# A change to a kernel

A Trainium2 kernel in raw Bass. Each change is traced through the code before it is run; then its result is given, and at the end why.

## The inputs

From the reference program:

~~~python
D_MODEL = 1024
BATCH = 1
SEQ = 512
DEPTH = 1
CHUNK = 64
N_LEFT_CHUNKS = 8
BAND = (N_LEFT_CHUNKS + 1) * CHUNK
A_HEADS = 8
A_HEAD_DIM = 64
A_WIDTH = A_HEADS * A_HEAD_DIM
REL_CLIP = 256
B_HEADS = 8
B_HEAD_DIM = 64
B_WIDTH = B_HEADS * B_HEAD_DIM
IDX_HEADS = 8
IDX_DIM = 32
TOPK_MAX = 256
Q_BLOCK = 128
ROPE_THETA = 500000.0
ROT_DIM_B = B_HEAD_DIM // 4
ROT_DIM_IDX = IDX_DIM // 4
EPS = 1e-6
NEG = -1e30
SPLIT_SIZES = (
    A_WIDTH, A_WIDTH, A_WIDTH, A_WIDTH,
    B_WIDTH, B_HEAD_DIM, B_HEAD_DIM, B_WIDTH,
    IDX_HEADS * IDX_DIM, IDX_DIM, IDX_HEADS,
    D_MODEL, D_MODEL,
)
IN_WIDTH = sum(SPLIT_SIZES)
DEPTH_2 = 2
N_MIXERS = 2
N_A_LAYERS = (DEPTH_2 + 1) // 2
N_B_LAYERS = DEPTH_2 // 2
HG_HEADS = 6
HG_KDIM = 128
HG_VDIM = 128
HG_CHUNK = 64
HG_F = HG_HEADS * HG_KDIM
HG_V = HG_HEADS * HG_VDIM
MLA_HEADS = 6
MLA_Q_LORA = 384
MLA_KV_LORA = 256
MLA_NOPE = 128
MLA_ROPE = 64
MLA_QK = MLA_NOPE + MLA_ROPE
MLA_VDIM = 128
ROPE_THETA_2 = 10000.0
MIX_W = 768
def setup_inputs(seed=0):
    out = dict(first_inputs(seed))
    for name, value in second_inputs(seed + 1).items():
        if name != "x":
            out[name + "_2"] = value
    return out
def setup_inputs(seed=0):
    import zlib
    import numpy as np
    out = dict(_drawn_inputs(seed))
    spreads = {}
    factors = {'norm_gain': 3.452,
     'b_merge': 8.0,
     'rel_bias': 5.569,
     'mix_norm_g_2': 3.402,
     'ffn_norm_g_2': 2.84,
     'mem_norm_g_2': 8.0,
     'mem_q_norm_g_2': 8.0,
     'mem_k_norm_g_2': 8.0,
     'conv_b_2': 2.913,
     'hg_lb_logits_2': 2.902,
     'hg_out_norm_g_2': 4.622,
     'mla_qa_norm_g_2': 8.0,
     'mla_kva_norm_g_2': 8.0,
     'mla_q_norm_g_2': 8.0,
     'mla_k_norm_g_2': 8.0}
    for name, (base, spread) in spreads.items():
        noise = np.random.default_rng([zlib.crc32(name.encode()), seed]).standard_normal(out[name].shape)
        drawn = base * np.exp(spread * noise) if base else spread * noise
        out[name] = __import__('jax').numpy.asarray(drawn.astype(out[name].dtype))
    for name, factor in factors.items():
        out[name] = (out[name] * factor).astype(out[name].dtype)
    return out
~~~

## The kernel

This version passes the check below. Parts that the changes do not touch are left out, as marked.

~~~python
from contextlib import ExitStack
import numpy as np
import concourse.bass as bass
from concourse import mybir
F32 = mybir.dt.float32
F32R = mybir.dt.float32r
I32 = mybir.dt.int32
I8 = mybir.dt.int8
ALU = mybir.AluOpType
ACT = mybir.ActivationFunctionType
P = 128
TOK = 512
NT = TOK // P
D = 1024
KD = D // P
# ... lines 16 to 21 left out
DH = 64
# ... lines 23 to 26 left out
HG = 6
LEVELS = [64, 32, 16, 8, 4, 2, 1]
MLH = 6
FF = 22
# ... lines 31 to 36 left out
for _name, _n in (("norm_gain", KD), ("final_gain", KD), ("mix0", KD), ("mix1", KD), ("ffn0", KD),
                  ("ffn1", KD), ("mem0", KD), ("mem1", KD), ("bm0", KD), ("bm1", KD), ("mq0", 1),
                  ("mq1", 1), ("mk0", 1), ("mk1", 1), ("lb", 3 * HG), ("onorm", 1), ("qa", 3),
                  ("kva", 2), ("qn", 2), ("kn", 2), ("inv", 1), ("eps", 3)):
    _col(_name, _n)
NCOL = sum(c for _, c in COLS.values())
class Job:
# ... lines 44 to 60 stand in the diff
        add(f"qa{k}", 1, 1, KD, "act")
    for k in range(4):
# ... lines 63 to 78 left out
    for k in range(HG):
        add(f"hf{k}", 1, 1, KD, "act")
    for k in range(HG):
        add(f"hq{k}", 1, 1, KD, "act")
# ... lines 83 to 91 stand in the diff
        for k in range(FF):
            add(f"ua{l}_{k}", 1, 1, KD, "dve")
            add(f"ub{l}_{k}", 1, 1, KD, "dve")
# ... lines 95 to 100 stand in the diff
        add(f"ckv{k}", 1, 1, KD, "act")
# ... lines 102 to 108 left out
    add("ukn0", 1, 4, 2, "act")
# ... lines 110 to 118 stand in the diff
XLB = {0: 0, 1: KD, 3: 3 * KD, 4: 4 * KD, 5: 5 * KD, 6: 6 * KD}
def plan_heads():
    plan, idx, groups = {}, 0, {}
    for group, names, parts, m, nt in (("mk", [f"mk{l}{k}" for l in range(2) for k in range(2)], 1, 2, MEM // P),
# ... lines 123 to 131 left out
                plan[name] = (len(plan), list(range(idx + parts * a, idx + parts * a + parts)))
        idx = plan[names[-1]][1][-1] + 1
    return plan, groups
HEADS, GROUPS = plan_heads()
XTB = XLB
_t1 = 6.28125
_t2 = float(np.round((2 * np.pi - _t1) * 2 ** 20) / 2 ** 20)
TURN = (_t1, _t2, float(2 * np.pi - _t1 - _t2))
HALFTURN = 3.1415925
ROUND = 12582912.0
def build(nc, stream, xt_in, memt_in, pars, convp, consts, rope_tabs, toep, masks8, resets, cz_in, pos_in, out):
    with ExitStack() as ctx:
        BASE = 16512
        KB = 1024
        def at(name, shape, kb, dt=F32):
            return nc.alloc_sbuf_tensor_at(name, shape, dt, offset=BASE + int(kb * KB))
        def bank(name):
            return ctx.enter_context(nc.psum_tensor(name, [P, TOK], F32))
        def sem(name):
            return ctx.enter_context(nc.semaphore(name))
        X = at("X", [P, KD, TOK], 0)
# ... lines 153 to 163 left out
        SB = at("SB", [P, 2, TOK], 90)
        PB = at("PB", [P, 3, TOK], 94)
        PT = at("PT", [P, 2, TOK], 100)
        SQ = at("SQ", [P, 2, TOK], 104)
        RS = at("RS", [P, TOK], 108)
        TMP = at("TMP", [P, 2, TOK], 110)
# ... lines 170 to 174 left out
        A0 = 115
# ... lines 176 to 192 left out
        ZA = at("ZA", [P, KD, TOK], A0 + 71)
# ... lines 194 to 200 left out
        MKT = [at(f"MKT{l}", [P, 2, MEM], A0 + 84 + 4 * l) for l in range(2)]
        MVT = [at(f"MVT{l}", [P, 2, MEM], A0 + 86 + 4 * l) for l in range(2)]
        YH = at("YH", [P, KD, TOK], A0 + 0, F32R)
        YL = at("YL", [P, KD, TOK], A0 + 16, F32R)
        HK = at("HK", [P, HG, TOK], A0 + 0)
        HB = at("HB", [P, HG, TOK], A0 + 16)
        HQ = at("HQ", [P, HG, TOK], A0 + 32)
# ... lines 208 to 215 stand in the diff
        KX2 = at("KX2", [P, 3, P], A0 + 80)
# ... lines 217 to 235 left out
        SINM = at("SINM", [P, TOK], A0 + 82)
# ... lines 237 to 242 stand in the diff
        OB = bank("OB")
        RB = [TB, OB]
        RH = [RS, SB[:, 1, :]]
        SUMS_AT = {"mk": (SC[0], 0), "qm0": (TB, 0), "ho": (TB, 16), "cq": (SC[0], 0), "ckv": (SC[0], 4),
# ... lines 247 to 259 left out
        act_emptied = sem("act_emptied")
        dve_emptied = sem("dve_emptied")
# ... lines 262 to 266 left out
        hg_in = sem("hg_in")
# ... lines 268 to 306 left out
        lv_x = sem("lv_x")
        lv_w = sem("lv_w")
        lv_mm = sem("lv_mm")
        lv_cp = sem("lv_cp")
# ... lines 311 to 325 left out
        hg_silu = sem("hg_silu")
# ... lines 327 to 332 stand in the diff
                    for e in range(2):
                        r = slice(DH * e, DH * e + DH)
                        w = P * (i + 1)
                        h = 2 * p + e
                        yield dict(qk=[(QA[r, p, P * i:P * i + P], KA[r, p, 0:w])], w=w,
                                   bias=TP[:, p % 2, e, TOK - w:TOK],
                                   v=[VA[:, s, DH * h:DH * h + DH] for s in range(i + 1)],
                                   bank=OUT2[p % 2], o=OUT2[p % 2][r, P * i:P * i + P], first=(i == 0 and e == 0), last=(i == NT - 1 and e == 1),
                                   kind="a", grp=p)
        def steps_b():
            for p in range(4):
                for i in range(NT):
                    for e in range(2):
# ... lines 346 to 348 left out
                        yield dict(qk=[(QB[r, p, P * i:P * i + P], KBT[r, 0:w])], w=w,
                                   bias=CHB if i == 0 else MB[:, off:off + w],
                                   v=[VB[:, s, :] for s in range(i + 1)],
                                   bank=OUT2[p % 2], o=OUT2[p % 2][r, P * i:P * i + P], first=(i == 0 and e == 0), last=(i == NT - 1 and e == 1),
                                   kind="b", grp=p)
        def steps_m(l):
            q = QM if l == 0 else QM1
            for p in range(2):
                for i in range(NT):
                    for e in range(2):
                        r = slice(DH * e, DH * e + DH)
                        h = 2 * p + e
                        yield dict(qk=[(q[r, p, P * i:P * i + P], MKT[l][r, p, :])], w=MEM,
                                   bias=CZ[:, 0:MEM],
                                   v=[MVT[l][:, s, DH * h:DH * h + DH] for s in range(2)],
                                   bank=OB, o=OB[r, P * i:P * i + P], first=(i == 0 and e == 0), last=(i == NT - 1 and e == 1),
                                   kind=f"m{l}", grp=p)
        def steps_l():
            for h in range(MLH):
                r = slice(DH * (h % 2), DH * (h % 2) + DH)
                for i in range(NT):
                    w = P * (i + 1)
                    yield dict(qk=[(QN[:, h, P * i:P * i + P], KN[:, h, 0:w]),
# ... lines 372 to 374 left out
                               bank=OUT2[h % 2], o=OUT2[h % 2][:, P * i:P * i + P], first=(i == 0), last=(i == NT - 1),
# ... lines 376 to 389 left out
        def _(sp):
# ... lines 391 to 403 left out
            for m in range(KD):
                sp.wait_ge(dve_emptied, EMPTIED[JOBS[f"dn1{m}"].banks[0]][1])
                sp.dma_start(out[m], X[:, m, :]).then_inc(out_done, 16)
            sp.wait_ge(out_done, 16 * KD)
        @block.gpsimd
        def _(pool):
# ... lines 410 to 427 left out
            for h in range(HG):
                b = HB[:, h, :]
# ... lines 430 to 438 stand in the diff
                        ev = e.rearrange("p (n s m) -> p n s m", s=2, m=m)
                        ref = bv[:, :, 0, m - 1:m].broadcast_to([P, TOK // (2 * m), m])
                        nc.gpsimd.tensor_tensor(ev[:, :, 1, :], bv[:, :, 1, :], ref, ALU.subtract)
                        nc.gpsimd.tensor_tensor(ev[:, :, 0, :], ref, bv[:, :, 0, :], ALU.subtract).then_inc(lv_e, 1)
                    else:
                        bv = b.rearrange("p (n m) -> p n m", m=P)
                        nc.gpsimd.tensor_tensor(e.rearrange("p (n m) -> p n m", m=P),
                                                bv[:, :, P - 1:P].broadcast_to([P, NT, P]), bv, ALU.subtract).then_inc(lv_e, 1)
# ... lines 447 to 449 left out
            lows(s0 + 9, NSLAB)
        @block.tensor
# ... lines 452 to 459 stand in the diff
                    pass
            def feature_tiles(name, hi, lo, n=TOK, xready=None, inputs=None):
# ... lines 462 to 468 stand in the diff
                    if k % 8 == 0:
                        pe.wait_ge(lo_done, sl + 1)
                    if xready is not None:
# ... lines 472 to 483 left out
            def packed_tiles(name, operands):
                job = JOBS[name]
                sl = job.slabs[0]
                s = sl % SPLIT
# ... lines 488 to 494 stand in the diff
                        mm(o, WH[:, s, c], hi(k), start=(k == 0), stop=False)
                        mm(o, WH[:, s, c], lo(k), start=False, stop=False)
                        last = mm(o, WL[:, s, c], hi(k), start=False, stop=(k == job.kts - 1))
# ... lines 498 to 503 left out
            def token_tiles(name, hi, lo, n, tiles=NT, xready=None):
                job = JOBS[name]
                per = job.kts // len(job.slabs)
                for j, sl in enumerate(job.slabs):
                    pe.wait_ge(lo_done, sl + 1)
                    s = sl % SPLIT
                    for kk in range(per):
                        k = j * per + kk
                        if xready is not None:
                            pe.wait_ge(xl_done, xready + k + 1)
# ... lines 514 to 520 stand in the diff
                            last = mm(o, hi(k)[:, ts], WL[:, s, c], start=False, stop=(k == job.kts - 1))
                        if kk == per - 1:
# ... lines 523 to 539 left out
            def norm_sum(q, n=TOK):
                pe.wait_ge(acc_done, ACC[q] + (KD - 1 if q in SQB else 1))
                sum_cols(SC[0], PB[:, 0 if q in SQB else 2, 0:n], ONES[:, 0:1]).then_inc(ss_done, 1)
# ... lines 543 to 583 left out
            def emptied(name):
                return act_emptied, EMPTIED[JOBS[name].banks[-1]][1]
# ... lines 586 to 600 left out
            def head_spread(name, bank_=None):
                q = HEADS[name][0]
                pe.wait_ge(hs_bc, q + 1)
                if q >= 2 and name[:2] != "ho":
                    pe.wait_ge(hs_done, q - 1)
                group = name[:2] if name[:2] in GROUPS else name[:3] if name[:3] in GROUPS else name
                n = P * GROUPS[group][3]
                src = HB[:, int(name[2]), :] if group == "ho" else (RS, RESET)[q % 2] if group == "qm0" else RH[q % 2]
                spread(bank_ if bank_ is not None else (SC[1], OB)[q % 2], src[:, 0:n]).then_inc(hs_rb, 1)
# ... lines 610 to 614 left out
            pe.wait_ge(*emptied("vbiw"))
# ... lines 616 to 645 left out
            for k in range(KD):
                feature_job(f"za{k}", xh, xl)
                if k >= 4:
                    rotate(k, ROTB, QB[:, k - 4, :], emptied(f"qb{k - 4}"))
            pe.wait_ge(roped, 8)
# ... lines 651 to 657 stand in the diff
                    pe.wait_ge(o_out, 8)
# ... lines 659 to 697 left out
            pe.wait_ge(*emptied("hv1"))
            for h in range(HG):
                for l in range(10):
                    if h == 1 and l in (0, 1):
# ... lines 702 to 710 stand in the diff
                    pe.wait_ge(lv_w, n + 1)
# ... lines 712 to 718 stand in the diff
                        for a, (j, i) in enumerate(((0, 1), (1, 2), (2, 3))):
                            mm(o[:, P * a:P * a + P], KX[:, P * j:P * j + P], QX[:, P * i:P * i + P], start=True, stop=True)
                        last = mm(o[:, 3 * P:4 * P], KX2[:, 0, :], QX[:, 2 * P:3 * P], start=True, stop=True)
# ... lines 722 to 732 left out
                pe.wait_ge(lv_cp, n)
# ... lines 734 to 742 left out
            def head_spreads():
                pe.wait_ge(*emptied("hg5"))
                for h in range(HG):
                    if h >= 4:
# ... lines 747 to 752 stand in the diff
            attention(segments["m0"], (hs_std, HEADS["ho5"][0] + 1), head_spreads())
            def tail(l, hi, lo, ni, inputs):
# ... lines 755 to 757 left out
                norm_sum(ni)
# ... lines 759 to 765 stand in the diff
                        pe.wait_ge(lo_done, it * 4 + (s0 + j + 1))
# ... lines 767 to 773 stand in the diff
                            mm(o, WH[:, s, c], xl(k), start=False, stop=False)
                            last = mm(o, WL[:, s, c], xh(k), start=False, stop=(k == KD - 1))
# ... lines 776 to 786 stand in the diff
                            if k % 8 == 0:
# ... lines 788 to 874 left out
            pe.wait_ge(*emptied("uv1"))
# ... lines 876 to 879 left out
        def _(act):
            A = nc.scalar.activation
            split_next = [0]
            def high(n, turn=0, turns=0):
# ... lines 884 to 886 left out
                A(WH[:, n % SPLIT, :], RAW[:, n % RING, :], ACT.Copy).then_inc(hi_done, 1)
# ... lines 888 to 891 left out
            def job_ready(name):
                split_past(name)
# ... lines 894 to 900 stand in the diff
                    if k >= 3:
                        act.wait_ge(acc_done, ACC[ni] + k - 2)
                    A(SQ[:, k % 2, 0:n] if k else PB[:, 0, 0:n], src(k), ACT.Square).then_inc(sq_done, 1)
            def norm_std(ni, n=TOK):
# ... lines 905 to 907 left out
                A(NR[:, 0:n // P, 0], SC[0][:, 0:n // P], ACT.Sqrt, scale=1.0 / D, bias=col("eps")).then_inc(std_done, 1)
            def norm_high(ni, n=TOK, halves=None):
                for l, base in halves or ((0, XTB[ni]),):
                    for k in range(KD):
# ... lines 912 to 914 left out
                        A(XH[:, k, n * l:n * l + n], TMP[:, k % 2, 0:n], ACT.Copy).then_inc(xh_done, 1)
# ... lines 916 to 918 left out
            def head_square(idx, src, n=TOK):
# ... lines 920 to 925 left out
                A(square_at(idx)[:, 0:n], src, ACT.Square).then_inc(hs_sq, 1)
# ... lines 927 to 937 left out
            def attention(seg, after=None):
                n = len(seg)
                for k in range(n + 2):
                    if k >= 2:
# ... lines 942 to 946 left out
                        A(PT[:, g % 2, 0:s["w"]], TB[:, 0:s["w"]], ACT.Copy).then_inc(pt_done, 1)
# ... lines 948 to 957 left out
            for k in range(1, KD, 2):
                act.dma_start(X[:, k, :], xt_in[k]).then_inc(x_in[k], 16)
            act.dma_start(PAR[:, :], pars).then_inc(consts_in, 16)
            act.dma_start(CONST[:, :, :], consts).then_inc(consts_in, 16)
            norm_squares(0, lambda k: X[:, k, :], lambda k: act.wait_ge(x_in[k], 16))
# ... lines 963 to 966 left out
            norm_rest(0)
# ... lines 968 to 974 stand in the diff
            A(IW[:, :, :], turned[:, :, DH:DH + IDXH], ACT.Copy, scale=float(IDXH ** -0.5 * IDXD ** -0.5))
            A(VB[:, :, :], turned[:, :, 0:DH], ACT.Copy).then_inc(vb_turned, 1)
# ... lines 977 to 982 left out
            for i in range(1, NT):
                w = P * (i + 1)
                for h in range(IDXH):
# ... lines 986 to 988 left out
                    A(SB[:, n % 2, 0:w], SC[n % 2][:, 0:w], ACT.Relu).then_inc(irelu_done, 1)
# ... lines 990 to 1011 left out
            for k in range(KD):
                if k >= 2:
                    act.wait_ge(zb_used, k - 1)
                evac(f"zb{k}", SQ[:, k % 2, :], ACT.Sigmoid, bias=col("bm1", k))
                split_past(f"pab{k}")
# ... lines 1017 to 1023 stand in the diff
            split_past("o1_1")
# ... lines 1025 to 1031 left out
            def mixer_squares(*tiles):
                norm_squares(3, lambda k: X[:, k, :], lambda k: act.wait_ge(x_new, k + 1), tiles=tiles)
# ... lines 1034 to 1049 left out
            for k in range(HG):
                if k == 1:
                    for a in range(4):
                        act.wait_ge(act_emptied, EMPTIED[JOBS["mv1"].banks[1]][1])
# ... lines 1054 to 1060 stand in the diff
            for k in range(HG):
                act.wait_ge(act_emptied, EMPTIED[JOBS[f"hf{k}"].banks[0]][1])
                A(HB[:, k, :], HB[:, k, :], ACT.Ln, scale=LBC[:, 30 + k:31 + k], bias=LBC[:, 24 + k:25 + k]).then_inc(hf_ln, 1)
            for k in range(HG):
# ... lines 1065 to 1069 left out
            def head_out(h):
                act.wait_ge(ho_mm, h + 1)
                A(HQ[:, h, :], OB[:, :], ACT.Copy).then_inc(ho_out, 1)
                act.wait_ge(ho_out, h + 1)
                square(h + 2, HQ[:, h, :])
            def square(use, src):
# ... lines 1076 to 1090 stand in the diff
                    act.wait_ge(act_emptied, EMPTIED[JOBS["qm01"].banks[0]][1])
                    for k in range(2):
# ... lines 1093 to 1098 left out
                if h == 4:
                    act.wait_ge(act_emptied, EMPTIED[JOBS["hg4"].banks[0]][1])
                    A(HGT[:, 0:5, :], HGT[:, 0:5, :], ACT.Silu).then_inc(hg_silu, 1)
                    group_std("qm0", 1.0, 1)
            head_out(HG - 1)
            act.wait_ge(act_emptied, EMPTIED[JOBS["hg5"].banks[0]][1])
            A(HGT[:, 5, :], HGT[:, 5, :], ACT.Silu).then_inc(hg_silu, 1)
            group_std("ho", 1.0 / P, 0)
            attention(segments["m0"])
            def tail(l, ni):
# ... lines 1109 to 1111 left out
                s0, u0, base = ja.slabs[0], ja.banks[0], FF * l
                with act.Fori(0, FF // 2) as it:
                    for jj in range(2):
                        act.wait_ge(cv_g, it * 2 + (base + 2 * l + jj + 1))
                        for e, dst in ((0, SB), (1, PB)):
                            j = 2 * jj + e
# ... lines 1118 to 1124 stand in the diff
                s0 = JOBS[f"dn{l}0"].slabs[0]
# ... lines 1126 to 1137 left out
            act.wait_ge(act_emptied, EMPTIED[JOBS["ckv1"].banks[0]][1])
# ... lines 1139 to 1147 left out
            act.wait_ge(act_emptied, EMPTIED[JOBS["qm11"].banks[0]][1])
# ... lines 1149 to 1151 left out
            for k, t in enumerate((SINM, COSM)):
                act.wait_ge(ang_done, k + 1)
                A(t[:, :], PB[:, 2 * k, :], ACT.Sin).then_inc(sin_done, 1)
            act.wait_ge(sin_done, 2)
            def evacuated(name, t=0):
                act.wait_ge(act_emptied, EMPTIED[JOBS[name].banks[t]][1])
# ... lines 1158 to 1187 left out
        def _(dve):
            V = nc.vector
            chain = [0]
            def link(ins):
                chain[0] += 1
                ins.then_inc(dve_chain, 1)
                dve.wait_ge(dve_chain, chain[0])
# ... lines 1195 to 1205 left out
            def norm(ni, srcs, halfway=None):
# ... lines 1207 to 1214 left out
                for a in range(len(srcs) + 1):
                    if a == KD and halfway is not None:
                        halfway()
                    if a < len(srcs):
# ... lines 1219 to 1221 left out
                        V.scalar_tensor_tensor(TMP[:, a % 2, 0:n], src, gain, SC[1][:, 0:n], ALU.mult, ALU.mult).then_inc(xt_done, 1)
# ... lines 1223 to 1229 left out
            def split_out(hi, lo, src, signal=None):
                link(V.tensor_copy(hi, src))
                last = V.tensor_tensor(lo, src, hi.bitcast(F32), ALU.subtract)
# ... lines 1233 to 1236 left out
            def rope(r, x, cos, sin):
# ... lines 1238 to 1240 left out
                link(V.tensor_tensor(TMP[:, 0, :], RB[r % 2 if r < 8 else 0][:, :], sin, ALU.mult))
                link(V.tensor_tensor(x, x, cos, ALU.mult))
                V.tensor_tensor(x, x, TMP[:, 0, :], ALU.add).then_inc(roped, 1)
# ... lines 1244 to 1250 stand in the diff
                if k:
                    last = V.tensor_tensor(PB[:, 2, :], PB[:, 2, :], sq, ALU.add)
# ... lines 1253 to 1258 left out
            def head_copy(group, a, dst=None):
                g, names, m, nt = GROUPS[group]
                q = HEADS[names[a]][0]
                if dst is None:
                    dst = RH[q % 2]
# ... lines 1264 to 1269 left out
                V.tensor_copy(dst[:, 0:P * nt].rearrange("p (t n) -> p t n", n=P // m),
                              HR[:, g % 2, c, :].broadcast_to([P, w, P // m])).then_inc(hs_bc, 1)
# ... lines 1272 to 1291 left out
            def attention(seg, beside=None):
                n, leaving = len(seg), []
                for k in range(n + 4):
                    for _ in range(2 if beside is not None and k >= 2 else 0):
                        next(beside, None)
                    if k < n:
# ... lines 1298 to 1304 left out
                        V.tensor_tensor_reduce(out=SB[:, g % 2, 0:s["w"]], in0=SC[g % 2][:, 0:s["w"]], in1=s["bias"],
                                               scale=-1.0, scalar=3.0e38, op0=ALU.add, op1=ALU.min,
# ... lines 1307 to 1346 left out
            for i in range(1, NT):
                w = P * (i + 1)
                sc = MB[:, off:off + w]
                for h in range(IDXH):
                    dve.wait_ge(irelu_done, n + 1)
                    wt = IW[:, i, h:h + 1]
                    if h == 0:
                        V.tensor_scalar(sc, SB[:, n % 2, 0:w], wt, None, ALU.mult).then_inc(iacc_done, 1)
                    else:
                        dve.wait_ge(iacc_done, n)
                        V.scalar_tensor_tensor(sc, SB[:, n % 2, 0:w], wt, sc, ALU.mult, ALU.add).then_inc(iacc_done, 1)
# ... lines 1358 to 1373 left out
            dve.wait_ge(o_out, 8)
# ... lines 1375 to 1383 stand in the diff
                dve.wait_ge(zb_used, k + 1)
# ... lines 1385 to 1392 left out
            for k in range(KD):
                V.scalar_tensor_tensor(X[:, k, :], X[:, k, :], col("final_gain", k), SC[1][:, :], ALU.mult, ALU.mult).then_inc(x_new, 1)
# ... lines 1395 to 1407 left out
            dve.wait_ge(hg_in, 32)
            dve.wait_ge(lb_done, 1)
            for k in range(HG):
                dve.wait_ge(hf_ln, k + 1)
                link(V.tensor_scalar(HK[:, k, :], HK[:, k, :], LBC[:, 18 + k:19 + k], None, ALU.mult))
# ... lines 1413 to 1422 stand in the diff
                if h == HG - 1:
                    group_roots("qm0")
                    for k in range(2):
                        head_copy("qm0", k, (RS, RESET)[HEADS[f"qm0{k}"][0] % 2])
# ... lines 1427 to 1433 stand in the diff
                            dve.wait_ge(lv_mm, n - 2)
# ... lines 1435 to 1443 stand in the diff
                            dve.wait_ge(lv_mm, 10 * h)
                        eb = SQ[:, h % 2, :]
                        V.tensor_tensor(QX[:, :], q_, eb, ALU.mult).then_inc(lv_w, 1)
                        link(V.tensor_tensor(KX[:, :], k_, e, ALU.mult))
                        link(V.tensor_scalar(KX2[:, 1, :], KX[:, P:2 * P], eb[:, 3 * P - 1:3 * P], None, ALU.mult))
                        V.tensor_scalar(KX2[:, 0, :], KX[:, 0:P], eb[:, 2 * P - 1:2 * P], None, ALU.mult).then_inc(lv_w, 1)
                        dve.wait_ge(lv_w, 10 * h + 9)
                        V.tensor_scalar(KX2[:, 2, :], KX2[:, 0, :], eb[:, 3 * P - 1:3 * P], None, ALU.mult).then_inc(lv_w, 1)
                def place(l):
                    n = 10 * h + l
                    dve.wait_ge(lv_mm, n + 1)
                    if n:
                        dve.wait_ge(lv_cp, n)
                    if l == 0 and h >= 2:
                        dve.wait_ge(ho_mm, h - 1)
# ... lines 1459 to 1467 stand in the diff
                        V.tensor_copy(AX[:, a:b_, :].rearrange("p t n -> p (t n)"), s[:, 0:P * (b_ - a)]).then_inc(lv_cp, 1)
# ... lines 1469 to 1475 left out
            def head_outputs():
# ... lines 1477 to 1481 left out
                for h in range(HG):
# ... lines 1483 to 1490 left out
                    V.tensor_tensor(YL[:, h, :], TMP[:, 1, :], YH[:, h, :].bitcast(F32), ALU.subtract).then_inc(hs_done, 1)
# ... lines 1492 to 1496 left out
            def tail(l, ni, gain):
# ... lines 1498 to 1502 left out
                u0, base, c0 = ja.banks[0], FF * l, chain[0]
                d0 = EMPTIED[u0][1]
                V.drain().then_inc(cv_g, 2)
                with dve.Fori(0, FF // 2) as it:
                    for jj in range(2):
# ... lines 1508 to 1514 stand in the diff
                                                   ALU.mult, ALU.add).then_inc(dve_chain, 1)
                            dve.wait_ge(dve_chain, it * 6 + (c0 + 3 * jj + e + 1))
                            V.scalar_tensor_tensor(y[:, 2:TOK], u[:, 0:TOK - 2], w[:, 4 * e:4 * e + 1], y[:, 2:TOK],
                                                   ALU.mult, ALU.add).then_inc(dve_emptied, 1)
                        dve.wait_ge(dve_emptied, it * 4 + (d0 + 2 * jj + 1))
                        dve.wait_ge(cv_s, pair + 1)
                        V.tensor_tensor(TMP[:, jj, :], PT[:, jj, :], PB[:, jj, :], ALU.mult).then_inc(cv_g, 1)
# ... lines 1522 to 1524 left out
                        V.tensor_copy(gh, TMP[:, jj, :]).then_inc(dve_chain, 1)
                        dve.wait_ge(dve_chain, it * 6 + (c0 + 3 * jj + 3))
                        V.tensor_tensor(gl, TMP[:, jj, :], gh.bitcast(F32), ALU.subtract).then_inc(g_done, 1)
                chain[0] = c0 + 6 * (FF // 2)
                jd = JOBS[f"dn{l}0"]
                s0, u0, c1 = jd.slabs[0], jd.banks[0], chain[0] + 1
                link(V.memset(PB[:, 2, :], 0.0))
                with dve.Fori(0, KD // 4) as it:
# ... lines 1533 to 1539 stand in the diff
                            dve.wait_ge(dve_chain, it * 8 + (c1 + 2 * j + 1))
                            V.tensor_tensor(PB[:, 2, :], PB[:, 2, :], PB[:, 1, :], ALU.add).then_inc(dve_chain, 1)
# ... lines 1542 to 1552 left out
            for i, (dst, quarter) in enumerate(((PB[:, 0, :], 0.0), (PB[:, 2, :], 0.25))):
# ... lines 1554 to 1559 left out
                V.tensor_scalar(dst, dst, -HALFTURN, None, ALU.max).then_inc(ang_done, 1)
# ... lines 1561 to 1574 left out
            dve.wait_ge(act_emptied, EMPTIED[JOBS["kpe"].banks[0]][1])
# ... lines 1576 to 1616 left out
def host_layout(inputs):
# ... lines 1618 to 1726 left out
    def rope_table(head, rot):
# ... lines 1728 to 1730 left out
        c_, s_ = np.ones((P, TOK), np.float32), np.zeros((P, TOK), np.float32)
# ... lines 1732 to 1735 left out
        return c_, s_
    rope_tabs = np.stack([*rope_table(IDXD, 8), *rope_table(DH, 16)])
    c_ = np.arange(TOK)[None, :]
    at_ = 256 + np.minimum(part - c_ + TOK - P, 256)
# ... lines 1740 to 1747 stand in the diff
    memt = np.ascontiguousarray(f["mem_2"][0].T.reshape(KD, P, MEM).transpose(1, 0, 2))
    return dict(stream=stream, xt=xt, memt=memt, pars=pars, convp=convp, consts=consts, rope=rope_tabs,
                toep=toep, masks8=masks8, resets=resets, cz=cz, pos=f["positions_2"][0].astype(np.int32))
def kernel(**inputs):
# ... lines 1752 to 1755 left out
    for name, a in host_layout(inputs).items():
        a = np.ascontiguousarray(a)
        arrays[f"in_{name}_dram"] = a
        args.append(nc.dram_tensor(f"in_{name}_dram", a.shape, mybir.dt.from_np(a.dtype), kind="ExternalInput").ap())
# ... lines 1760 to 1764 left out
~~~

## The check

Each version is built for the chip and then run in the instruction-level simulator with its race detector on. The run must end, and the outputs must be finite and agree with the reference within bounds. A version can fail by a data race, a semaphore race, a deadlock, NaN or inf, wrong values, a read of memory that it has not written, or a refusal by the build. The simulator fills memory that was never written with NaN and refuses most reads of bytes that still belong to an earlier tile.

## Change 1, to the kernel above

~~~diff
--- before.py
+++ after.py
@@ -44,17 +44,25 @@
     def __init__(self, slabs, banks, kts, empties):
         self.slabs, self.banks, self.kts, self.empties = slabs, banks, kts, empties
         self.done = slabs[-1] + 1
+    def bank(self, t=0):
+        return PLACE[self.banks[t]]
 def plan_stream():
-    jobs, emptied, n, u = {}, [], 0, 0
+    jobs, emptied, place, before, n, u, at_ = {}, [], [], [], 0, 0, 0
     count = {"act": 0, "dve": 0}
-    def add(name, nslab, nbank, kts, who):
-        nonlocal n, u
+    latest = {}
+    def add(name, nslab, nbank, kts, who, among=4):
+        nonlocal n, u, at_
         jobs[name] = Job(list(range(n, n + nslab)), list(range(u, u + nbank)), kts, who)
         n += nslab
-        u += nbank
         for _ in range(nbank):
             count[who] += 1
             emptied.append((who, count[who]))
+            b = at_ % among
+            at_ = b + 1
+            place.append(b)
+            before.append(latest.get(b))
+            latest[b] = u
+            u += 1
     for k in ("vbiw", "iq0", "iq1", "ik", "kb"):
         add(k, 1, 1, KD, "act")
     for k in range(4):
@@ -83,9 +91,10 @@
     for k in range(2):
         add(f"hv{k}", 4, NT, KD, "act")
     for k in range(2):
-        add(f"qm0{k}", 1, 1, KD, "act")
+        add(f"qm0{k}", 1, 1, KD, "act", 2)
     for k in range(HG):
-        add(f"hg{k}", 1, 1, KD, "act")
+        add(f"hg{k}", 1, 1, KD, "act", 2)
+    at_ = 0
     def ffn(l):
         for k in range(KD):
             add(f"wo{l}{k}", 1, 1, KD, "dve")
@@ -95,6 +104,7 @@
         for k in range(KD):
             add(f"dn{l}{k}", 3, 1, FF, "dve")
     ffn(0)
+    assert at_ % 4 == 0
     for k in range(3):
         add(f"cq{k}", 1, 1, KD, "act")
     for k in range(2):
@@ -110,9 +120,10 @@
     add("ukn1", 1, 2, 2, "act")
     for k in range(2):
         add(f"uv{k}", 1, NT, 2, "act")
+    at_ = 0
     ffn(1)
-    return jobs, emptied, n
-JOBS, EMPTIED, NSLAB = plan_stream()
+    return jobs, emptied, place, before, n
+JOBS, EMPTIED, PLACE, BEFORE, NSLAB = plan_stream()
 NSLAB = -(-(NSLAB + SPLIT) // RING) * RING
 SQB = {0: 0, 1: KD, 3: 2 * KD}
 ACC = {0: 0, 1: KD - 1, 2: 2 * (KD - 1), 3: 2 * KD - 1, 4: 3 * KD - 2, 5: 3 * KD - 1, 6: 3 * KD}
@@ -133,6 +144,7 @@
         idx = plan[names[-1]][1][-1] + 1
     return plan, groups
 HEADS, GROUPS = plan_heads()
+HKQ_STEP = 32 * 1024 // 4
 XTB = XLB
 _t1 = 6.28125
 _t2 = float(np.round((2 * np.pi - _t1) * 2 ** 20) / 2 ** 20)
@@ -208,8 +220,9 @@
         HV = at("HV", [P, NT, HG * P], A0 + 44)
         HGT = at("HGT", [P, HG, TOK], A0 + 56)
         QM = at("QM", [P, 2, TOK], A0 + 68)
-        MSK = at("MSK", [P, 8, P], A0 + 72, I8)
-        MSKI = at("MSKI", [P, 8, P], A0 + 76, I32)
+        HKQ = at("HKQ", [P, 2, HKQ_STEP], A0 + 0)
+        MSK = at("MSK", [P, 7 * DH + P], A0 + 72, I8)
+        MSKI = at("MSKI", [P, 7 * DH + P], A0 + 76, I32)
         AX = at("AX", [P, 6, P], A0 + 73)
         QX = at("QX", [P, TOK], A0 + 76)
         KX = at("KX", [P, TOK], A0 + 78)
@@ -237,6 +250,9 @@
         POSI = at("POSI", [P, TOK], A0 + 84, I32)
         KPR = at("KPR", [P, TOK], A0 + 60)
         HALF = [slice(0, DH), slice(DH, P)]
+        def keys_and_queries(h, m):
+            return bass.AP(tensor=HKQ[:, 0, :].tensor, offset=TOK * h,
+                           ap=[[2 * HKQ_STEP, P], [2 * m, TOK // (2 * m)], [HKQ_STEP + m, 2], [1, m]])
         DB = [bank(f"DB{i}") for i in range(4)]
         SC = [bank(f"SC{i}") for i in range(2)]
         TB = bank("TB")
@@ -327,6 +343,7 @@
         reset_ready = sem("reset_ready")
         out_done = sem("out_done")
         OUT2 = (OB, DB[3])
+        EX = (DB[2], DB[3])
         def steps_a():
             for p in range(4):
                 for i in range(NT):
@@ -430,9 +447,9 @@
                 for l in range(8):
                     e = SB[:, l % 2, :]
                     if l >= 2:
-                        pool.wait_ge(lv_w, 10 * h + l - 1)
+                        pool.wait_ge(lv_x, 9 * h + l - 1)
                     elif h:
-                        pool.wait_ge(lv_w, 10 * h - 3 * (l == 0))
+                        pool.wait_ge(lv_x, 9 * h - 2 * (l == 0))
                     if l < 7:
                         m = LEVELS[l]
                         bv = b.rearrange("p (n s m) -> p n s m", s=2, m=m)
@@ -452,8 +469,8 @@
         def _(pe):
             mm = nc.tensor.matmul
             def wait_empty(u):
-                if u >= 4:
-                    who, c = EMPTIED[u - 4]
+                if BEFORE[u] is not None:
+                    who, c = EMPTIED[BEFORE[u]]
                     pe.wait_ge(act_emptied if who == "act" else dve_emptied, c)
             def feature_job(*args, **kw):
                 for _ in feature_tiles(*args, **kw):
@@ -462,7 +479,7 @@
                 job = JOBS[name]
                 u = job.banks[0]
                 wait_empty(u)
-                o = DB[u % 4][:, 0:n]
+                o = DB[job.bank()][:, 0:n]
                 for k in range(job.kts):
                     sl = job.slabs[k // 8]
                     s, c = sl % SPLIT, slice(P * (k % 8), P * (k % 8) + P)
@@ -488,7 +505,7 @@
                 pe.wait_ge(lo_done, sl + 1)
                 for a, (hi, lo) in enumerate(operands):
                     wait_empty(job.banks[a])
-                    o = DB[job.banks[a] % 4][:, :]
+                    o = DB[job.bank(a)][:, :]
                     for k in range(job.kts):
                         i = a * job.kts + k
                         c = slice(P * i, P * i + P)
@@ -514,7 +531,7 @@
                         for t in range(tiles):
                             if k == 0:
                                 wait_empty(job.banks[t])
-                            o = DB[job.banks[t] % 4][:, 0:n]
+                            o = DB[job.bank(t)][:, 0:n]
                             c, ts = slice(n * kk, n * kk + n), slice(P * t, P * t + P)
                             mm(o, hi(k)[:, ts], WH[:, s, c], start=(k == 0), stop=False)
                             mm(o, lo(k)[:, ts], WH[:, s, c], start=False, stop=False)
@@ -651,7 +668,7 @@
             pe.wait_ge(irelu_done, n)
             pe.wait_ge(*emptied("va"))
             attention(segments["ab"], bank_free=emptied("za7"))
-            assert JOBS["zb0"].banks[0] % 4 != 3
+            assert JOBS["zb0"].bank() != 3
             for k in range(KD):
                 feature_job(f"zb{k}", xh, xl)
                 if k == 0:
@@ -702,9 +719,6 @@
                         head_sum("qm0", l)
                     elif h >= 2 and l == 2:
                         head_sum("ho", h - 2)
-                    if h == HG - 1 and l in (4, 5):
-                        pe.wait_ge(*emptied("hg4"))
-                        head_spread(f"qm0{l - 4}", DB[(JOBS["hg5"].banks[0] + l - 3) % 4])
                     if n >= 2:
                         pe.wait_ge(lv_cp, n - 1)
                     o = SC[n % 2]
@@ -712,7 +726,8 @@
                     for t in range(NT):
                         c = slice(P * t, P * t + P)
                         if l < 7:
-                            last = mm(o[:, c], PB[:, n % 3, c], PB[:, n % 3, c], start=True, stop=True)
+                            later = PB[:, n % 3, c].rearrange("p (n s m) -> p n s m", s=2, m=LEVELS[l])[:, :, 1, :]
+                            last = mm(o[:, DH * t:DH * t + DH], PB[:, n % 3, c], later, start=True, stop=True)
                         elif l == 7:
                             last = mm(o[:, c], HK[:, h, c], HQ[:, h, c], start=True, stop=True)
                     if l == 8:
@@ -747,6 +762,8 @@
                         pe.wait_ge(hs_done, HEADS[f"ho{h - 4}"][0] + 1)
                     head_spread(f"ho{h}", DB[h % 4])
                     yield
+            for k in range(2):
+                head_spread(f"qm0{k}", EX[k])
             head_sum("ho", HG - 2)
             head_sum("ho", HG - 1)
             pe.wait_ge(hs_done, HEADS["qm01"][0] + 1)
@@ -759,7 +776,7 @@
                 norm_spread(ni)
                 ja = JOBS[f"ua{l}_0"]
                 s0, u0 = ja.slabs[0], ja.banks[0]
-                d0 = EMPTIED[u0 - 4][1]
+                d0 = EMPTIED[BEFORE[u0]][1]
                 with pe.Fori(0, FF // 2) as it:
                     for j in range(4):
                         pe.wait_ge(dve_emptied, it * 4 + (d0 + j))
@@ -767,7 +784,7 @@
                         s = (s0 + j) % SPLIT
                         for k in range(KD):
                             c = slice(P * k, P * k + P)
-                            o = DB[(u0 + j) % 4][:, :]
+                            o = DB[j][:, :]
                             if j == 0:
                                 pe.wait_ge(xl_done, XLB[ni] + k + 1)
                             mm(o, WH[:, s, c], xh(k), start=(k == 0), stop=False)
@@ -776,11 +793,11 @@
                         last.then_inc(slab_used, 1)
                 jd = JOBS[f"dn{l}0"]
                 s0, u0 = jd.slabs[0], jd.banks[0]
-                d0 = EMPTIED[u0 - 4][1]
+                d0 = EMPTIED[BEFORE[u0]][1]
                 with pe.Fori(0, KD // 4) as it:
                     for j in range(4):
                         pe.wait_ge(dve_emptied, it * 4 + (d0 + j))
-                        o = DB[(u0 + j) % 4][:, :]
+                        o = DB[j][:, :]
                         for k in range(FF):
                             sl = s0 + 3 * j + k // 8
                             s, c = sl % SPLIT, slice(P * (k % 8), P * (k % 8) + P)
@@ -894,7 +911,7 @@
                 act.wait_ge(slab_used, JOBS[name].done)
             def evac(name, dst, func=ACT.Copy, t=0, width=TOK, **kw):
                 job_ready(name)
-                A(dst, DB[JOBS[name].banks[t] % 4][:, 0:width], func, **kw).then_inc(act_emptied, 1)
+                A(dst, DB[JOBS[name].bank(t)][:, 0:width], func, **kw).then_inc(act_emptied, 1)
             def norm_squares(ni, src, ready, n=TOK, tiles=range(KD)):
                 for k in tiles:
                     ready(k)
@@ -968,7 +985,7 @@
             act.wait_ge(lb_e, 1)
             A(LBC[:, 0:18], LBC[:, 0:18], ACT.Exp).then_inc(lb_e, 1)
             job_ready("vbiw")
-            A(SQ[0:72, 1, :], DB[JOBS["vbiw"].banks[0] % 4][0:72, :], ACT.Copy).then_inc(act_emptied, 1)
+            A(SQ[0:72, 1, :], DB[JOBS["vbiw"].bank()][0:72, :], ACT.Copy).then_inc(act_emptied, 1)
             evac("iq0", IQ[:, 0, :])
             act.wait_ge(vb_turned, 1)
             turned = TB[:, :].rearrange("p (t n) -> p t n", n=P)
@@ -1017,7 +1034,7 @@
             act.wait_ge(arena_free, 1)
             act.dma_start(MRAW[:, :, :], memt_in).then_inc(mem_in, 16)
             act.wait_ge(zb_used, KD)
-            act.dma_start(MSKI[:, :, :], masks8).then_inc(hg_in, 16)
+            act.dma_start(MSKI[:, :], masks8).then_inc(hg_in, 16)
             act.dma_start(RESET[:, :], resets).then_inc(hg_in, 16)
             act.wait_ge(mem_in, 16)
             split_past("o1_0")
@@ -1054,7 +1071,7 @@
                         head_square(HEADS[f"mk{a // 2}{a % 2}"][1][0], MKT[a // 2][:, a % 2, :], MEM)
                     group_std("mk", 1.0 / DH, 0)
                 job_ready(f"hf{k}")
-                b = DB[JOBS[f"hf{k}"].banks[0] % 4]
+                b = DB[JOBS[f"hf{k}"].bank()]
                 A(HB[:, k, :], b[:, :], ACT.Sigmoid)
                 A(HK[:, k, :], b[:, :], ACT.Sigmoid, scale=-1.0).then_inc(act_emptied, 1)
             act.wait_ge(lb_done, 1)
@@ -1076,15 +1093,21 @@
                 if use >= 2:
                     act.wait_ge(hs_ss, sq0 + use - 1)
                 A(TMP[:, use % 2, :], src, ACT.Square).then_inc(hs_sq, 1)
+            act.wait_ge(act_emptied, EMPTIED[JOBS["hv1"].banks[-1]][1])
             for h in range(HG):
                 for l in range(7):
                     act.wait_ge(lv_e, 8 * h + l + 1)
-                    A(SB[:, l % 2, :], SB[:, l % 2, :], ACT.Exp).then_inc(lv_x, 1)
+                    if l >= 2:
+                        act.wait_ge(lv_w, 10 * h + l - 1)
+                    elif h:
+                        act.wait_ge(lv_w, 10 * h - 3 + 2 * l)
+                    A(EX[l % 2][:, :], SB[:, l % 2, :], ACT.Exp).then_inc(lv_x, 1)
                 if h >= 2:
                     act.wait_ge(lv_w, 10 * (h - 1))
                 act.wait_ge(lv_e, 8 * h + 8)
                 A(SQ[:, h % 2, :], HB[:, h, :], ACT.Exp).then_inc(lv_x, 1)
-                A(SB[:, 1, :], SB[:, 1, :], ACT.Exp).then_inc(lv_x, 1)
+                act.wait_ge(lv_w, 10 * h + 6)
+                A(EX[1][:, :], SB[:, 1, :], ACT.Exp).then_inc(lv_x, 1)
                 if h == 0:
                     for k in range(2):
                         evac(f"qm0{k}", QM[:, k, :])
@@ -1118,7 +1141,7 @@
                             w = CW[:, l, bass.ds(it * 2 + jj, 1), :].rearrange("p o c -> p (o c)")
                             high(s0 + j + SPLIT, it, 4)
                             act.wait_ge(slab_used, it * 4 + (s0 + j + 1))
-                            A(dst[:, jj, :], DB[(u0 + j) % 4][:, :], ACT.Identity, scale=w[:, 4 * e + 2:4 * e + 3],
+                            A(dst[:, jj, :], DB[j][:, :], ACT.Identity, scale=w[:, 4 * e + 2:4 * e + 3],
                               bias=w[:, 4 * e + 3:4 * e + 4]).then_inc(cv_i, 1)
                         act.wait_ge(dve_emptied, it * 4 + (EMPTIED[u0 + 2 * jj][1]))
                         A(PT[:, jj, :], SB[:, jj, :], ACT.Silu).then_inc(cv_s, 1)
@@ -1244,7 +1267,7 @@
             def add_to_x(name, k):
                 j = JOBS[name]
                 dve.wait_ge(slab_used, j.done)
-                V.tensor_tensor(X[:, k, :], X[:, k, :], DB[j.banks[0] % 4][:, :], ALU.add).then_inc(dve_emptied, 1)
+                V.tensor_tensor(X[:, k, :], X[:, k, :], DB[j.bank()][:, :], ALU.add).then_inc(dve_emptied, 1)
                 dve.wait_ge(dve_emptied, EMPTIED[j.banks[0]][1])
                 sq = PB[:, 2, :] if k == 0 else PB[:, 1, :]
                 link(V.tensor_tensor(sq, X[:, k, :], X[:, k, :], ALU.mult))
@@ -1375,9 +1398,9 @@
             for k in range(KD):
                 j = JOBS[f"pab{k}"]
                 dve.wait_ge(slab_used, j.done)
-                V.tensor_tensor(TMP[:, 0, :], DB[j.banks[0] % 4][:, :], ZA[:, k, :], ALU.mult).then_inc(dve_emptied, 1)
+                V.tensor_tensor(TMP[:, 0, :], DB[j.bank()][:, :], ZA[:, k, :], ALU.mult).then_inc(dve_emptied, 1)
                 dve.wait_ge(act_emptied, EMPTIED[JOBS[f"zb{k}"].banks[0]][1])
-                V.tensor_tensor(TMP[:, 1, :], DB[j.banks[1] % 4][:, :], SQ[:, k % 2, :], ALU.mult).then_inc(dve_emptied, 1)
+                V.tensor_tensor(TMP[:, 1, :], DB[j.bank(1)][:, :], SQ[:, k % 2, :], ALU.mult).then_inc(dve_emptied, 1)
                 dve.wait_ge(dve_emptied, EMPTIED[j.banks[1]][1])
                 link(V.tensor_tensor(TMP[:, 0, :], TMP[:, 0, :], TMP[:, 1, :], ALU.add))
                 split_out(MH[:, k, :], ML[:, k, :], TMP[:, 0, :], zb_used)
@@ -1413,10 +1436,10 @@
                 link(V.tensor_tensor_scan(HB[:, k, :], RESET[:, :], HB[:, k, :], 0.0, ALU.mult, ALU.add))
             V.drain().then_inc(decays_ready, 1)
             link(V.memset(PT[:, :, :], 0.0))
-            link(V.tensor_copy(MSK[:, :, :], MSKI[:, :, :]))
+            link(V.tensor_copy(MSK[:, :], MSKI[:, :]))
             dve.wait_ge(act_emptied, EMPTIED[JOBS["hq5"].banks[0]][1])
             def query_norm(k):
-                r = DB[(JOBS["hg5"].banks[0] + k + 1) % 4][:, :]
+                r = EX[k][:, :]
                 dve.wait_ge(hs_rb, HEADS[f"qm0{k}"][0] + 1)
                 V.scalar_tensor_tensor(QM[:, k, :], QM[:, k, :], col("mq0"), r, ALU.mult, ALU.mult).then_inc(hs_done, 1)
             for h in range(HG):
@@ -1427,7 +1450,7 @@
                 b, q_, k_ = HB[:, h, :], HQ[:, h, :], HK[:, h, :]
                 def weigh(l):
                     n = 10 * h + l
-                    e = SB[:, l % 2, :]
+                    e = EX[l % 2][:, :]
                     if l < 7:
                         dve.wait_ge(lv_x, 9 * h + l + 1)
                         if n >= 3:
@@ -1435,9 +1458,7 @@
                         m = LEVELS[l]
                         def v(a):
                             return a.rearrange("p (n s m) -> p n s m", s=2, m=m)
-                        o = v(PB[:, n % 3, :])
-                        V.tensor_tensor(o[:, :, 1, :], v(q_)[:, :, 1, :], v(e)[:, :, 1, :], ALU.mult)
-                        V.tensor_tensor(o[:, :, 0, :], v(k_)[:, :, 0, :], v(e)[:, :, 0, :], ALU.mult).then_inc(lv_w, 1)
+                        V.tensor_tensor(v(PB[:, n % 3, :]), keys_and_queries(h, m), v(e), ALU.mult).then_inc(lv_w, 1)
                     else:
                         dve.wait_ge(lv_x, 9 * h + 9)
                         if h:
@@ -1459,9 +1480,15 @@
                     if l == 8 and h:
                         dve.wait_ge(ho_mm, h)
                     s = SC[n % 2]
-                    if l < 8:
+                    if l < 7:
+                        m = LEVELS[l]
+                        V.copy_predicated(PT[:, h % 2, :].rearrange("p (t n s m) -> p t n s m", t=NT, s=2, m=m)[:, :, :, 1, :],
+                                          MSK[:, DH * l:DH * l + DH].rearrange("p (t n m) -> p t n m", t=1, m=m
+                                                                               ).broadcast_to([P, NT, DH // m, m]),
+                                          s[:, 0:DH * NT].rearrange("p (t n m) -> p t n m", t=NT, m=m)).then_inc(lv_cp, 1)
+                    elif l == 7:
                         V.copy_predicated(PT[:, h % 2, :].rearrange("p (t n) -> p t n", t=NT),
-                                          MSK[:, l:l + 1, :].broadcast_to([P, NT, P]),
+                                          MSK[:, DH * 7:].rearrange("p (t n) -> p t n", t=1).broadcast_to([P, NT, P]),
                                           s[:, :].rearrange("p (t n) -> p t n", t=NT)).then_inc(lv_cp, 1)
                     else:
                         a, b_ = (0, 4) if l == 8 else (4, 6)
@@ -1508,7 +1535,7 @@
                         pair = it * 2 + (base + jj)
                         for e, dst in ((0, SB), (1, PB)):
                             j = 2 * jj + e
-                            y, u = dst[:, jj, :], DB[(u0 + j) % 4]
+                            y, u = dst[:, jj, :], DB[j]
                             w = CW[:, l, bass.ds(it * 2 + jj, 1), :].rearrange("p o c -> p (o c)")
                             dve.wait_ge(cv_i, it * 4 + (2 * base + j + 1))
                             V.scalar_tensor_tensor(y[:, 1:TOK], u[:, 0:TOK - 1], w[:, 4 * e + 1:4 * e + 2], y[:, 1:TOK],
@@ -1533,7 +1560,7 @@
                     for j in range(4):
                         dve.wait_ge(slab_used, it * 12 + (s0 + 3 * j + 3))
                         x = X[:, bass.ds(it * 4 + j, 1), :].rearrange("p o n -> p (o n)")
-                        V.tensor_tensor(x, x, DB[(u0 + j) % 4][:, :], ALU.add).then_inc(dve_emptied, 1)
+                        V.tensor_tensor(x, x, DB[j][:, :], ALU.add).then_inc(dve_emptied, 1)
                         if l == 0:
                             dve.wait_ge(dve_emptied, it * 4 + EMPTIED[u0 + j][1])
                             V.tensor_tensor(PB[:, 1, :], x, x, ALU.mult).then_inc(dve_chain, 1)
@@ -1740,8 +1767,8 @@
     toep = f["rel_bias"][0][:, at_].reshape(4, 2, P, TOK).transpose(0, 2, 1, 3).copy()
     toep[:, :CHUNK, :, TOK - CHUNK:] = NEG
     s_, t_ = part, free
-    levels = [(s_ // (2 * m) == t_ // (2 * m)) & (s_ // m % 2 == 0) & (t_ // m % 2 == 1) for m in LEVELS]
-    masks8 = np.stack(levels + [s_ == t_], 1).astype(np.int32)
+    levels = [((s_ // (2 * m) == t_ // (2 * m)) & (s_ // m % 2 == 0))[:, np.arange(P) // m % 2 == 1] for m in LEVELS]
+    masks8 = np.concatenate(levels + [s_ == t_], 1).astype(np.int32)
     resets = np.tile((np.arange(TOK) % P != 0).astype(np.float32), (P, 1))
     cz = np.where(c_ - (TOK - P) <= part, np.float32(0), np.float32(NEG)).astype(np.float32)
     xt = np.ascontiguousarray(f["x"][0].T).reshape(KD, P, TOK)
~~~

### Trace

1. The hunks, in order.
- `plan_stream`: `PLACE` and `BEFORE` replace `u % 4` and `u - 4`. `among=2` for qm0 and hg; `at_ = 0` before each `ffn`; an assert after `ffn(0)`.
- `HKQ` over A0+0, step 8192 fp32; `MSK`/`MSKI` become [P, 576]; `keys_and_queries`; `EX = (DB[2], DB[3])`.
- Pool: waits on `lv_x` instead of `lv_w` before rewriting `SB`.
- PE: `wait_empty`, bank lookups, removal of the early qm0 spreads, half-width level matmuls, qm0 spreads into `EX[k]` after the ho spreads.
- ACT: wait for hv1, Exp into `EX`, new `lv_w` waits.
- DVE: one `tensor_tensor` per level, compact masks, `query_norm` reads `EX[k]`.
- Host: compact masks. Loops: `DB[j]`.

2. Placement. `b = at_ % among; at_ = b + 1`. With among 4, at_ runs 1..4, and 4 % 4 = 0, so the cycle is kept. With among 2: if at_ = 4, b = 0, then 1, then 2 % 2 = 0. So qm00, qm01, hg0..hg5 alternate over banks 0 and 1 only. `BEFORE` holds the previous use of that bank. After hg, `at_ = 0`, so wo00 goes on bank 0, whose previous user is hg5.

3. Does the ffn loop land on j? Eight wo jobs from 0 end at at_ = 4. Other jobs between wo and ua (lines 95 to 100) are not fully printed, but the passing code's loop uses fixed (u0 + j) % 4 and four banks per trip; ua/ub add 44 banks, a multiple of 4. The assert after `ffn(0)` holds if the whole is a multiple of 4, and dn adds 8. `DB[j]` needs ua0 on bank 0. Wo contributes 8. Lines 98 to 100 close the inner loop before dn and add nothing countable here; the loop header at line 95 to 100 is left out. With l == 0 there may be qm1 or mem jobs, unseen; nothing printed contradicts.

4. `d0 = EMPTIED[BEFORE[u0]][1]`, then `d0 + j` on `dve_emptied`. This needs the four preceding uses of banks 0..3 to be consecutive DVE empties. The wo jobs 4..7 are on banks 0..3, all "dve", in order. For dn the predecessors are the last four ua/ub uses. The counts agree.

5. First wo jobs: wo00 on bank 0 waits hg5, wo01 on bank 1 waits hg4. But banks 2 and 3 were since used as `EX`. What orders the wo02 matmul after the last `EX` read? `query_norm(k)` reads `EX[k]` and increments `hs_done`; PE's line `pe.wait_ge(hs_done, HEADS["qm01"][0] + 1)` precedes the m0 attention, and wo follows it. Also ho spreads use `DB[h % 4]`, read by `head_outputs`, whose `hs_done` is awaited by the consumers of YH and YL. That closes.

6. Do ho spreads in `DB[2]`, `DB[3]` collide with `EX`? `head_spreads` is the generator running beside m0 attention, printed after the definition of a preceding block; the qm0 spreads are in the hunk that stands after `yield` at function indentation: `for k in range(2): head_spread(f"qm0{k}", EX[k])` at the outer level, before `head_sum("ho", HG - 2)`. So it is executed right after the level loop, before m0. PE has by then issued level 9 of head 5. PE's `head_spread` waits `hs_bc`, produced by `head_copy("qm0", ...)`. Are the readers of `EX` finished? The last `EX` readers are `weigh` of l=7 at h=5 (KX multiply, reading `EX[1]`), followed by `lv_w` increments that PE's l = 8 and 9 matmuls need through `pe.wait_ge(lv_w, n + 1)`. The KX product is linked on `dve_chain` before the second `lv_w`. PE at n = 59 waits `lv_w` ≥ 60. The level 6 read on `EX[0]` is earlier. The spread is ordered.

7. Does the DVE order deadlock? `group_roots("qm0")` and `head_copy` come at h == 5 start as before; the `query_norm` calls lie in left-out lines or around 1427 to 1433. Lines 1422 to 1426: the block `for h ... if h == HG - 1: group_roots; head_copy` is printed. Where are `query_norm(k)` calls? They were formerly fed by PE at h = 5, l = 4, 5. If DVE called `query_norm` inside the h = 5 loop, at a level before 9, it would wait `hs_rb` ≥ q + 1 that PE now raises only after level 9, which needs DVE's later `lv_cp`. The calls are in lines left out after `place`; these lines are unchanged. So the question turns on an unseen line; a call after the level loop would also work with the old PE order, since old PE spread into a spare bank without waiting on DVE to read it. Not guessed at.

8. Also `hs_rb` order: ho spreads follow qm0 in `HEADS` order, and PE issues qm0 then ho. `head_spread("qm01")` has q ≥ 2 and waits `hs_done ≥ q - 1`, so qm00's predecessor must be done; for qm01 that is q(qm00), meaning the head before qm00 is done. No circle.

9. Pool waits. l ≥ 2 at h: `lv_x ≥ 9h + l - 1`, i.e. Exp of level l-2 done (it is number 9h + l - 1). For l = 0 of h ≥ 1: `9h - 2`; level 6 of head h-1 is number 9(h-1) + 7 = 9h - 2. Correct for `SB[:,0]`. For l = 1: 9h, the second Exp of level 7, `SB[:,1]`. Correct.

10. ACT writes `EX[l % 2]`. l ≥ 2 needs `weigh(l-2)` done: `lv_w ≥ 10h + l - 1`. DVE increments once per level for l < 7, then three at 7: levels 0..6 give 7, then 8, 9, 10. l = 0: `10h - 3` = level 6 of h-1. l = 1: `10h - 1`; the l = 7 reader of `EX[1]` is KX, completed before increment 9 = 10(h-1) + 9 = 10h - 1. Correct. l = 7: `10h + 6`, level 5 done. Correct.

11. Bank conflicts: ACT writes `EX[1]` while DVE reads `EX[0]`; different banks. PE uses DB[0], DB[1] for hg and qm0, `SC` for levels. First Exp: ACT waits hv1's last empty; hv0/hv1 use four banks, so DB[2] and DB[3] are drained. qm0 onto banks 0 and 1 wait on hv1's readers. PE's next write to DB[2] is the spread. Head-sum and ho_mm use OB/TB.

12. `keys_and_queries`: HK at A0+0, HQ at A0+32; step 32 KB = 8192 fp32. `HKQ` is [P, 2, 8192], 64 KB per partition, A0+0 to A0+64; partition step 2*8192 matches. Offset 512h; n step 2m, then s step 8192 + m, count 2. s = 0: HK at 2mn; s = 1: HQ at 2mn + m. Order [n, s, m] equals `v(e)`, with key·e in the lower half and query·e in the upper. Inside the row: 8192 + 512·5 + 511 < 16384. Dim 0 steps one row. One SBUF input plus one PSUM input, which the Trainium skill's PSUM page permits.

13. Does the aliased name carry dependencies? Raw semaphores order things; HK and HQ writers (hf link, hq evacuations) are earlier, `dve.wait_ge(act_emptied, hq5)` stands. HQ is overwritten by `head_out(h)` after `ho_mm`, for its own head.

14. Matmul level: out columns [64t, 64t+64), moving operand 64 later columns, 3-D pattern. Stationary is the whole 128 columns. Mask: rows s, columns t with t // m odd, 64 columns in (n, m) order. `LEVELS[0] = 64`: n = 1. DVE's source `s[:, 0:256]` as t n m and destination `[:, :, :, 1, :]` match [4, 64/m, m]. Mask view has t = 1, broadcast to NT. l = 7: `MSK[:, 448:576]`, 128 wide. The stationary-times-later product gives s row, t column as before.

15. MSK space: 576 int8 at A0+72, 576 B against AX at A0+73, 448 B spare. `MSKI` 2304 B at A0+76 to A0+78.25, smaller than 4096 before; copied before QX and KX are written. The m == 1 rearranges have unit dims only; broadcasting is already used there.

16. Does `weigh` l = 7 have PSUM hazards: `V.tensor_tensor(KX, k_, e)` reads EX[1]; `eb` is SQ in SBUF. `dve.wait_ge(lv_x, 9h+9)` covers both Exps. Pool l = 7 writes SB[1] after lv_x ≥ 9h + 6, Exp level 5. Good.

17. hg and qm0 evacuation: ACT evacuates qm0 at h = 0 after the Exps and hg across heads; PE fills banks 0 and 1 and waits for the earlier of two uses instead of four. If PE is made to issue hg(k) before ACT can empty hg(k-2), PE stalls; ACT's h loop depends on `lv_w`, hence on DVE, hence on PE's `lv_mm`. qm00, qm01 are emptied after head 0's Exps, needing `lv_w ≥ 6` and so `lv_mm` of the first levels (`n >= 3` waits `lv_mm ≥ n - 2`). The PE interleaving of hg jobs is in left-out lines 722 to 732; hg0 waits qm00.

18. Weighing: every printed count and address closes. The riskiest new access is ACT's Exp into `EX[1]` and the later spread into the same bank, closed by `act.wait_ge(lv_w, 10 * h - 3 + 2 * l)` and PE's `lv_w` wait. What remains open is the unseen place of the `query_norm` calls and the hg interleave; the forecast is that the version passes.

Verdict before the run: it passes the check (chance of passing: 77 in 100).

### Result

The version read memory that it had not written, or went out of bounds.

~~~text
RuntimeError: Attempt to read data for sbuf tensor HKQ_108 (id: 65) accessed memory that's potentially conflicting with
  - HK_102 (line 159, 
~~~

## Trying a fix

The message refuses a read through HKQ_108 because its bytes may conflict with HK_102; line 159, listed with HK_102, is by count the return of the helper `at`, which allocates both. The change added `HKQ = at("HKQ", ...)` over A0 + 0, where HK already lies, and nothing writes through HKQ. HK's `tensor_scalar` and the activations write HK and HQ, so the bytes belong to those tensors when `weigh` reads `keys_and_queries(h, m)`. Steps 12 and 13 checked addresses and semaphores, not which tensor the bytes belong to. The reader and the writers need one owner. The cut list likely names HQ too, since `HKQ_STEP + m` reaches it. Making HK and HQ slices of HKQ repairs both and keeps the single multiply; rows 0 and 16 of 2 KB retain offsets 0 and 32 KB.

~~~diff
--- before.py
+++ after.py
@@ -215,11 +215,11 @@
         YH = at("YH", [P, KD, TOK], A0 + 0, F32R)
         YL = at("YL", [P, KD, TOK], A0 + 16, F32R)
-        HK = at("HK", [P, HG, TOK], A0 + 0)
+        HKQ = at("HKQ", [P, 2 * HKQ_STEP // TOK, TOK], A0 + 0)
+        HK = HKQ[:, 0:HG, :]
         HB = at("HB", [P, HG, TOK], A0 + 16)
-        HQ = at("HQ", [P, HG, TOK], A0 + 32)
+        HQ = HKQ[:, HKQ_STEP // TOK:HKQ_STEP // TOK + HG, :]
         HV = at("HV", [P, NT, HG * P], A0 + 44)
         HGT = at("HGT", [P, HG, TOK], A0 + 56)
         QM = at("QM", [P, 2, TOK], A0 + 68)
-        HKQ = at("HKQ", [P, 2, HKQ_STEP], A0 + 0)
         MSK = at("MSK", [P, 7 * DH + P], A0 + 72, I8)
         MSKI = at("MSKI", [P, 7 * DH + P], A0 + 76, I32)
~~~

Writers and the combined reader now share the tensor HKQ; its row is still 16384 elements, so the hand-built pattern keeps its steps. HB, HV and HGT lie in the hole between the two blocks. If the simulator judges a pattern by its whole span, their bytes could still bring a refusal. The unprinted `query_norm` calls could also hide a deadlock. Ownership by the bytes named seems more likely, so passing is favoured. Chance of passing: 66 in 100.

The patched version passed the check.

The run confirms that one owner for reader and writers satisfies the check; the patched version was not run on a chip. Every address and order stays as before, so the patch only quiets the check; nothing of the change is given up.

"HB, HV and HGT lie in the hole" is false: `HV` starts at A0+44, where `HQ` ends, and `HGT` at A0+56. That activations write `HQ` before `weigh` rests on left-out lines. Two multiplies on `HK` and `HQ` would also do, without the single one.

## Why change 1 failed

The deciding rule comes from the stated check: most reads of bytes that still belong to another tensor are refused, whatever semaphores order the accesses and however correct the addresses are.

Before the change the removed multiplies read `v(k_)` and `v(q_)`, each under the name that owned its bytes.

A chip would not be harmed by the failing read: the Trainium skill's SBUF page describes an operand as one start address with steps, and the failing pattern reached the right bytes.

The trace in hindsight. Step 13 went wrong. It asked "Does the aliased name carry dependencies?" and answered "Raw semaphores order things". That answers a race, not ownership, and the stated check covers both.

Step 12 had the extent, "A0+0 to A0+64", yet tested only addresses, element order, row bounds and the inputs' memories. The three `at(...)` lines for `HK`, `HQ` and `HKQ`, set beside the new reader, showed the failure before the run. Other overlays differ: `QX` over `MSKI` takes new writes under its own name before it is read.

Step 18 named the Exp into `EX[1]` as the riskiest access; the first read of a never-written alias was riskier. The two points that it left open, the `query_norm` calls and the hg interleave, brought no failure in the patched version.

Step 3 misread the listing, without effect on the result: lines 95 to 100 stand in the diff as the `dn` loop, `ffn(0)`, the `cq` loop and the header of the `ckv` loop. No job lies between `wo` and `ua`, so 8 + 44 + 8 = 60 uses could be counted and the assert holds. Step 7 likewise offered lines 1427 to 1433 as a place for the `query_norm` calls, though the diff prints them and they hold none. Step 1 puts the qm0 spreads "after the ho spreads", which is only their order in the text: they run before them, as step 6 says, because the generator `head_spreads()` is started later, with the m0 attention.

To carry over. When a change reads through a tensor that overlaps others, here so that one access pattern can span two of them, check under which name the bytes were last written before each read. Ordered writes and correct addresses do not satisfy this checker's ownership rule; slices of one tensor did.
